# A change to a kernel

A Trainium2 kernel in raw Bass. Each change is traced through the code before it is run; then its result is given, and at the end why.

## The inputs

From the reference program:

~~~python
D_MODEL = 1024
BATCH = 1
SEQ = 256
DEPTH = 2
CHUNK = 64
D_HEAD = 64
QBLOCK = 128
ROPE_THETA = 10000.0
EPS = 1e-6
A_HEADS = 4
A_DV = 2 * D_HEAD
B_HEADS = 8
B_LOOKBACK = 8
B_BAND = (B_LOOKBACK + 1) * CHUNK
B_MAX_REL = 256
B_REL_SIZE = CHUNK + B_MAX_REL
C_HEADS = 4
C_DV = 2 * D_HEAD
N_BRANCH = 3
D_FF = 2816
A_QK = A_HEADS * 2 * D_HEAD
A_V = A_HEADS * A_DV
B_QKV = B_HEADS * D_HEAD
C_QK = C_HEADS * D_HEAD
C_V = C_HEADS * C_DV
SPLITS = (A_QK, A_QK, A_V, B_QKV, B_QKV, B_QKV, C_QK, C_QK, C_V, C_V, N_BRANCH * D_MODEL)
IN_COLS = sum(SPLITS)
DEPTH_2 = 1
GRID_W = 64
CTX_LEN = 256
D_MIX = D_MODEL
F_WIDTH = D_MIX // 4
N_FGROUPS = 4
FGROUP_DIM = F_WIDTH // N_FGROUPS
SSD_WIDTH = D_MIX - F_WIDTH
SSD_HEAD_DIM = 64
SSD_HEADS = SSD_WIDTH // SSD_HEAD_DIM
SSD_GROUPS = 4
HEADS_PER_GROUP = SSD_HEADS // SSD_GROUPS
D_STATE = 128
BC_WIDTH = SSD_GROUPS * D_STATE
CONV_DIM = SSD_WIDTH + 2 * BC_WIDTH
D_CONV = 7
CHUNK_2 = 128
XBC_OFF = F_WIDTH + SSD_WIDTH
def setup_inputs(seed=0):
    out = dict(first_inputs(seed))
    for name, value in second_inputs(seed + 1).items():
        if name != "x":
            out[name + "_2"] = value
    return out
def setup_inputs(seed=0):
    import zlib
    import numpy as np
    out = dict(_drawn_inputs(seed))
    spreads = {}
    factors = {'ffn1_norm': 3.332,
     'a_q_norm': 4.504,
     'a_k_norm': 4.52,
     'a_lambda_q1': 4.159,
     'a_subln': 4.328,
     'b_q_norm': 8.0,
     'b_k_norm': 8.0,
     'c_out_norm': 16.975,
     'ffn2_norm': 4.953,
     'b_ada_2': 13.679,
     'g_post_mix_2': 23.712,
     'g_post_ffn_2': 23.832,
     'conv_b_2': 46.529,
     'd_skip_2': 46.222,
     'g_ssd_2': 23.336,
     'a_lambda_q2': 3.685,
     'b_rel_bias': 3.731,
     'ctx_2': 8.0,
     'c_ctx_2': 7.156,
     'g_pre_mix_2': 7.481,
     'g_pre_ffn_2': 6.224,
     'a_log_2': 3.793}
    for name, (base, spread) in spreads.items():
        noise = np.random.default_rng([zlib.crc32(name.encode()), seed]).standard_normal(out[name].shape)
        drawn = base * np.exp(spread * noise) if base else spread * noise
        out[name] = __import__('jax').numpy.asarray(drawn.astype(out[name].dtype))
    for name, factor in factors.items():
        out[name] = (out[name] * factor).astype(out[name].dtype)
    return out
~~~

## The kernel

This version passes the check below. Parts that the changes do not touch are left out, as marked.

~~~python
import math
from contextlib import ExitStack
import numpy as np
import concourse.bass as bass
from concourse import mybir
F32 = mybir.dt.float32
F32R = mybir.dt.float32r
ALU = mybir.AluOpType
ACT = mybir.ActivationFunctionType
AX = mybir.AxisListType
P = 128
D = 1024
KT = D // P
S = 256
ST = S // P
# ... lines 16 to 20 left out
EPS = 1e-6
# ... lines 22 to 34 left out
WOUT20 = WIN20 + WIN2_SLABS
FFN30 = WOUT20 + 4
BLOCK2_SLABS = FFN30 + FFN_SLABS
N_SLABS = DEPTH * LAYER_SLABS + BLOCK2_SLABS
# ... lines 39 to 44 stand in the diff
def ada_of(f, i):
    return ADA_FFN * f + i - 2 if f < N_ADA // ADA_FFN and 2 <= i < 2 + ADA_FFN else None
# ... lines 47 to 49 left out
CHUNK_OF = {what: c for c, what in enumerate(ORDER)}
# ... lines 51 to 55 left out
    after = {}
# ... lines 57 to 79 left out
        self.eng, self.sem, self.n = eng, sem, 0
    def done(self, ins):
        self.n += 1
        ins.then_inc(self.sem, 1)
        self.eng.wait_ge(self.sem, self.n)
# ... lines 85 to 103 left out
XC = 6
# ... lines 105 to 109 left out
RB = 258
def build_program(nc, t):
    ctx = ExitStack()
    base = [1280]
    def at(name, shape, dtype, offset):
        return nc.alloc_sbuf_tensor_at(name, shape, dtype, offset=offset)
# ... lines 116 to 127 left out
    xT = sb("xT", [P, KT, S])
    gains_all = sb("gains_all", [P, 3 * DEPTH * KT])
    hhi0 = operand_base()
    hhi = sb("hhi", [P, KT, S], F32R)
    hlo = sb("hlo", [P, KT, S], F32R)
    ident = sb("ident", [P, P])
    ones = sb("ones", [P, P])
# ... lines 135 to 140 left out
    f0 = base[0]
# ... lines 142 to 152 left out
    rscale = sb("rscale", [P, RB])
# ... lines 154 to 156 left out
    a0 = base[0]
    qkA = sb("qkA", [P, ST, 2, 512])
    ada_rows = at("ada_rows", [P, 256], F32, a0)
    gx = at("gx", [P, 2, 512], F32, a0)
# ... lines 161 to 170 left out
    sq = at("sq", [P, KT, S], F32, t0)
# ... lines 172 to 181 left out
    v0 = base[0]
# ... lines 183 to 236 left out
    w1 = at("w1", [P, ST, 512], F32, h2)
# ... lines 238 to 242 left out
    assert d0 + 12288 == v0
    xdt = at("xdt", [P, ST, 2, 768], F32, v0)
    dA_rows = [[at(f"dA_rows{tt}{d}", [P, NH, P], F32, first) for d, first in enumerate(homes)]
# ... lines 246 to 251 stand in the diff
    small2 = at("small2", [P, 1000], F32, p0 + 4096)
    dtT = at("dtT", [P, S], F32, p0 + 8128)
    seg1 = p0 + 9152
    assert seg1 + 12288 <= e0 + 8192, (seg1, e0)
# ... lines 256 to 261 stand in the diff
        return small2[:, sm_at[0] - n:sm_at[0]]
    affn, gmix, gffn = part2(8), part2(8), part2(8)
# ... lines 264 to 268 left out
    ps = ctx.enter_context(nc.psum_tensor("ps", [P, 8, 512], F32))
    ps_flat = ps[:, :, :].rearrange("p b n -> p (b n)")
    def sem(name):
        return ctx.enter_context(nc.semaphore(name))
# ... lines 273 to 275 left out
    used = [sem(f"slab_used{s}") for s in range(NS)]
# ... lines 277 to 286 left out
    gx_ready, h_hi_ready, h_lo_ready, sq_ready = (sem(n) for n in ("gx_ready", "h_hi_ready", "h_lo_ready", "sq_ready"))
    ssum_done, var_ready, rsq_ready, r_ready = (sem(n) for n in ("ssum_done", "var_ready", "rsq_ready", "r_ready"))
    gate_scaled, gate_evac, sig_ready, hid_ready, hid_hi_ready, hid_lo_ready = (
        sem(n) for n in ("gate_scaled", "gate_evac", "sig_ready", "hid_ready", "hid_hi_ready", "hid_lo_ready"))
# ... lines 291 to 294 left out
    att_free = sem("att_free")
# ... lines 296 to 311 stand in the diff
        sem(n) for n in ("csq_ready", "csum_done", "cvar_ready", "crsq_ready", "crs_ready", "cnorm_ready", "cmod_ready"))
# ... lines 313 to 316 left out
        sem(n) for n in ("cdt_done", "csums_done", "h0_ready"))
    dt_abs, dt_exp, dt_u, dt_ln, a_exp, dA_ready = (sem(n) for n in ("dt_abs", "dt_exp", "dt_u", "dt_ln", "a_exp", "dA_ready"))
    sq2_ready, sum2_done, var2_ready, rsq2_ready = (sem(n) for n in ("sq2_ready", "sum2_done", "var2_ready", "rsq2_ready"))
# ... lines 320 to 323 left out
        sem(n) for n in ("base_ready", "conv_ready", "conv_low", "conv_sig", "conv_silu"))
# ... lines 325 to 337 stand in the diff
    TA, SA1, SA0, TB, WA, PVA, SB1, SB0, TC, WB1, PVB1, WB0, PVB0, SC, PVC, TYAB, TYC = range(NATT)
    def slab_used(eng, g):
        eng.wait_ge(used[PLACE[g] % NS], PLACE[g] // NS + 1)
    def ada_used(eng, a):
        eng.wait_ge(used[ADA_PLACE[a] % NS], ADA_PLACE[a] // NS + 1)
    def wait_chunk(eng, c):
        if c % 2 == 0 and c < 22:
# ... lines 345 to 350 stand in the diff
    @block.sync
    def _(sp):
        sp.dma_start(gains_all[:, :], t["gains"]).then_inc(gains_landed, 16)
        for j in range(4):
            sp.dma_start(xT[:, 2 * j:2 * j + 2, :], t["x"][:, 2 * j:2 * j + 2, :]).then_inc(x_landed[j], 16)
        loaded = [0]
        def load(g):
            while loaded[0] <= PLACE[g]:
                i = loaded[0]
                slot, n = i % NS, i // NS
                if n > 0:
                    sp.wait_ge(used[slot], n)
                sp.dma_start(raw[:, slot, :], t["w"][i]).then_inc(landed[slot], 16)
                loaded[0] += 1
        for l in range(DEPTH):
            first = l * LAYER_SLABS
            for pos in range(LAYER_SLABS):
                if pos == PROJ0 - 6:
                    at_least(sp, y_ready, 3 * l)
                    sp.dma_start(pv[:, :], t["pv"][l]).then_inc(pv_landed, 16)
                if pos == PROJ0 + 2:
                    at_least(sp, br_evac, 6 * l)
# ... lines 373 to 383 stand in the diff
        for j in range(4):
            sp.wait_ge(x_final, j + 1)
            sp.dma_start(t["out"][:, 2 * j:2 * j + 2, :], xT[:, 2 * j:2 * j + 2, :]).then_inc(out_stored, 16)
        sp.wait_ge(out_stored, 64)
    @block.gpsimd
    def _(pool):
        step = Steps(pool, pool_step)
        def cut_lo(g):
            slot = PLACE[g] % NS
            pool.wait_ge(hi_done[slot], SPLITS[g])
            for c in (slice(0, SLAB // 2), slice(SLAB // 2, SLAB)):
                ins = pool.tensor_tensor(wlo[:, slot, c], raw[:, slot, c], whi[:, slot, c].bitcast(F32), ALU.subtract)
            ins.then_inc(lo_done[slot], 1)
        def per_head(out, x, w):
            form = "p (h d) -> p h d"
            return pool.tensor_tensor(out.rearrange(form, d=64), x.rearrange(form, d=64),
                                      w.unsqueeze(2).to_broadcast([P, NH, 64]), ALU.mult)
        for n in range(NF3):
            for j in range(1, 4):
                pool.wait_ge(sq_ready, 4 * n + j + 1)
                ins = pool.tensor_tensor(sq[:, 0:2, :], sq[:, 0:2, :], sq[:, 2 * j:2 * j + 2, :], ALU.add)
                if j < 3:
# ... lines 406 to 412 stand in the diff
                step.done(ins)
                for k in range(1, 4):
                    ins = pool.tensor_tensor(csq[:, 0:2, :], csq[:, 0:2, :], csq[:, 2 * k:2 * k + 2, :], ALU.add)
                    if k < 3:
                        step.done(ins)
# ... lines 418 to 423 left out
        for j in range(4):
            pool.wait_ge(hc_hi_ready, j + 1)
            c = slice(2 * j, 2 * j + 2)
            pool.tensor_tensor(hlo[:, c, :], ctxT[:, c, :], hhi[:, c, :].bitcast(F32), ALU.subtract).then_inc(hc_lo_ready, 1)
        cut_lo(CTX0)
        cut_lo(CTX0 + 1)
        for j in range(N_CTX):
# ... lines 431 to 433 left out
            for h in range(2):
                c = 2 * j + h
                if 1 <= c <= 10:
                    cols = slice(h * S, (h + 1) * S)
                    dst = cxs_t[:, c - 1, :] if c <= XC else cb_t[:, c - 1 - XC, :]
# ... lines 439 to 446 left out
        b2 = BLOCK2_0
# ... lines 448 to 451 left out
        for p in range(5, WOUT20):
            for j in (2 * (p - 5), 2 * (p - 5) + 1):
                pool.wait_ge(conv_sig, j + 1)
                dst = xs_t[:, j, :] if j < XC else b_t[:, j - XC, :] if j < 10 else c_t[:, j - 10, :]
                pool.tensor_tensor(dst, pre[:, j % 3, :], cex[:, j % 3, :], ALU.mult).then_inc(conv_silu, 1)
# ... lines 457 to 475 left out
        for j in range(3):
            if j == 2:
                cut_lo(b2 + WOUT20 + 2)
            pool.wait_ge(z_sig, j + 1)
# ... lines 480 to 487 stand in the diff
        def cut_hi(g):
            if N_SLABS <= g < CTX0:
                return
            slot = PLACE[g] % NS
            act.wait_ge(landed[slot], 16 * (PLACE[g] // NS + 1))
            act.activation(whi[:, slot, :], raw[:, slot, :], ACT.Copy).then_inc(hi_done[slot], 1)
# ... lines 494 to 507 left out
        def ada_evacuate(a, bank):
            ada_used(act, a)
            at_least(act, mods_summed, a)
            act.activation(ada_rows[:, :], ps[:, bank, 0:256], ACT.Copy).then_inc(rows_evac, 1)
        def token_rsqrt(n, width):
            act.wait_ge(var_ready, n + 1)
            step.done(act.activation(rsq0[:, 0:width], var[:, 0:width], ACT.Ln))
            act.activation(rsq0[:, 0:width], rsq0[:, 0:width], ACT.Exp, scale=-0.5).then_inc(rsq_ready, 1)
        def softplus_exp(v):
            act.wait_ge(dt_abs, v + 1)
            act.activation(du[v], dabs[v], ACT.Exp, scale=-1.0).then_inc(dt_exp, 1)
        def softplus_ln(v):
            act.wait_ge(dt_u, v + 1)
            act.activation(dln[v], dabs[v], ACT.Ln).then_inc(dt_ln, 1)
        def ffn(g0, f):
# ... lines 523 to 525 left out
            def hidden_hi(i):
# ... lines 527 to 529 left out
                act.activation(hid_hi[i % 2][:, :, :], t_hid[:, :], ACT.Copy).then_inc(hid_hi_ready, 1)
            def ctx_half(j):
                return slice(S if j == 0 else 0, S if j == N_CTX - 1 else 2 * S)
            def ctx_conv(i):
# ... lines 534 to 537 left out
                if j is not None:
# ... lines 539 to 543 left out
                    act.activation(cpre[:, j % 2, cols], ps[:, bank, cols], ACT.Copy).then_inc(cpre_evac, 1)
# ... lines 545 to 557 left out
            def ctx_tokens(i):
# ... lines 559 to 563 left out
                for h in range(2):
                    c = 2 * j + h
                    if 1 <= c <= 10:
                        q = c - 1 if c <= XC else c - 1 - XC
                        dst = (cxs_tok if c <= XC else cb_tok)[:, :, q * P:(q + 1) * P]
# ... lines 569 to 573 left out
            if f == 3:
                act.wait_ge(cmod_ready, 1)
                slab_used(act, g0 - 1)
                for j in range(4):
                    c = slice(2 * j, 2 * j + 2)
                    act.activation(hhi[:, c, :], ctxT[:, c, :], ACT.Copy).then_inc(hc_hi_ready, 1)
            cut_hi(g0 + 5)
            for i in range(1, FI):
# ... lines 582 to 584 left out
                if f == 2 and i == 1:
                    act.wait_ge(cvar_ready, 1)
                    step.done(act.activation(crsq[:, :], cvar[:, :], ACT.Ln))
                    act.activation(crsq[:, :], crsq[:, :], ACT.Exp, scale=-0.5).then_inc(crsq_ready, 1)
# ... lines 589 to 599 left out
        act.dma_start(ones[:, :], t["ones"]).then_inc(ones_landed, 16)
        for dst, src in ((ident, "ident"), (rope_cos, "rope_cos"),
                         (rope_sin, "rope_sin"), (decay, "decay")):
# ... lines 603 to 608 left out
        for l in range(DEPTH):
# ... lines 610 to 633 left out
            def group(g):
                slab_used(act, m + 2 * g + 1)
                for tt in range(ST):
                    ins = act.activation(group_out[g](tt), ps[:, 2 * (g % 2) + tt, :], ACT.Identity,
                                         scale=rscale[:, S + tt:S + tt + 1])
                ins.then_inc(proj_evac, 1)
            def head_squares(qk, dst, g):
                act.wait_ge(proj_evac, NGRP * l + g)
                act.activation(dst, qk[:, :, :, :].rearrange("p t c n -> p (t c n)"), ACT.Square).then_inc(head_sq, 1)
            def small_rsqrt(k, width):
                act.wait_ge(stats_ready, 4 * l + k + 1)
                step.done(act.activation(small[:, 32:32 + width], small[:, 0:width], ACT.Ln))
                act.activation(small[:, 32:32 + width], small[:, 32:32 + width], ACT.Exp,
                               scale=-0.5).then_inc(stats_rsq, 1)
            def evacuate(stage, dst, banks, first=2048):
                act.wait_ge(att_full, l * NATT + stage + 1)
                act.activation(dst, ps_flat[:, first:first + banks], ACT.Copy).then_inc(att_free, 1)
            def exps(k, score):
                act.wait_ge(max_ready, 4 * l + k + 1)
# ... lines 653 to 656 left out
                ins.then_inc(exps_ready, 1)
# ... lines 658 to 728 left out
            act.activation(yT_hi[:, 0:8, :], ps_flat[:, 2048:4096], ACT.Copy).then_inc(yT_hi_ready, 1)
# ... lines 730 to 737 left out
            act.activation(yT_hi[:, 8:12, :], ps_flat[:, 2048:3072], ACT.Copy).then_inc(yT_hi_ready, 1)
            cut_hi(m + 36)
            cut_hi(m + 37)
            for half in range(2):
                act.wait_ge(m_ready, 2 * l + half + 1)
                act.activation(m_hi[:, 4 * half:4 * half + 4, :], merged[:, 4 * half:4 * half + 4, :],
                               ACT.Copy).then_inc(m_hi_ready, 1)
# ... lines 745 to 754 left out
            token_rsqrt(n + 2, S)
            ffn(m, 2 * l + 1)
# ... lines 757 to 763 stand in the diff
            act.wait_ge(x_ready, 4 * NF3 - 3 + j)
            act.activation(sq[:, 2 * j:2 * j + 2, :], xT[:, 2 * j:2 * j + 2, :], ACT.Square).then_inc(sq2_ready, 1)
        cut_hi(b2 + 3)
        rsqrt2(0)
        cut_hi(b2 + 4)
# ... lines 769 to 775 left out
        for d in range(2):
            src = ps[:, 4 + 2 * d:6 + 2 * d, :].rearrange("p b (g n) -> p (b g) n", n=S)[:, :, 0:192]
# ... lines 778 to 793 left out
        def tokens(q):
            act.wait_ge(tok_done, q + 1)
            dst = xs_tok[:, :, 2 * q * P:(2 * q + 2) * P] if q < 3 else b_tok[:, :, 2 * (q - 3) * P:(2 * q - 4) * P]
            act.activation(dst.rearrange("p t (c n) -> p c t n", n=P), ps[:, 6, :].rearrange("p (c t n) -> p c t n", t=ST, n=P),
                           ACT.Copy).then_inc(tok_ready, 1)
        def seg_exps(v):
# ... lines 800 to 802 left out
                ins = act.activation(seg[2 * tt + d][:, 4 * n:4 * n + 4, :], ps[:, 4 + d, :].rearrange("p (h n) -> p h n", n=P),
                                     ACT.Exp)
# ... lines 805 to 812 stand in the diff
            if c in (9, 11, 13, 16, 18):
# ... lines 814 to 816 left out
            if kind == "dt":
                wait_chunk(act, c)
                act.activation(dtT[0:24, :], ps[0:24, c % 4, 0:S], ACT.Copy).then_inc(dtT_ready, 1)
# ... lines 820 to 827 left out
            else:
                wait_chunk(act, c)
# ... lines 830 to 837 stand in the diff
                conv_sigmoid(NCONV - 1)
                z_sigmoid(0)
        cut_hi(b2 + WOUT20 + 3)
# ... lines 841 to 843 left out
        act.activation(hhi[:, 0:2, :], u_t[:, :, :], ACT.Copy).then_inc(ycat_hi_ready, 1)
        for j in range(XC // 2):
            act.wait_ge(y_gated, j + 1)
            act.activation(sq[:, 2 * j:2 * j + 2, :], z_t[:, 2 * j:2 * j + 2, :], ACT.Square).then_inc(sq2_ready, 1)
        rsqrt2(1)
        for j in range(1, 4):
            act.wait_ge(y_normed, j)
# ... lines 851 to 864 stand in the diff
            act.activation(hhi[:, k, :], gx[:, k // 2 % 2, k % 2 * S:(k % 2 + 1) * S], ACT.Identity,
                           bias=mods[:, 3 * KT + k, 0:1]).then_inc(hx_hi_ready, 1)
        cut_hi(b2 + FFN30 + 3)
        ffn(b2 + FFN30, 2 * DEPTH)
        for j in range(4):
# ... lines 870 to 873 left out
            act.activation(sq[:, 2 * j:2 * j + 2, :], ps[:, j, :], ACT.Square).then_inc(sq2_ready, 1)
        rsqrt2(4)
    @block.tensor
    def _(pe):
# ... lines 878 to 907 left out
        def block3(out, slot, b, hi, lo, start, stop, skip=False):
            w_hi, w_lo = (w[:, slot, b * P:(b + 1) * P] for w in (whi, wlo))
            pe.matmul(out, w_hi, hi, start=start, stop=False, skip_group_check=skip)
            pe.matmul(out, w_lo, hi, start=False, stop=False, skip_group_check=skip)
            return pe.matmul(out, w_hi, lo, start=False, stop=stop, skip_group_check=skip)
# ... lines 913 to 925 left out
        def ffn(g0, f, n, h_hi, h_lo):
# ... lines 927 to 943 left out
            def ctx_first(i):
                bank = 6 - 2 * (i % 2)
                j = ctx_of(f, i)
                if j is not None:
# ... lines 948 to 950 left out
                    for c in range(1 if j == N_CTX - 1 else 2):
                        for k in range(KT):
                            ins = block3(ps[:, bank, c * S:(c + 1) * S], slot, c * KT + k, hhi[:, k, :], hlo[:, k, :],
                                         start=(k == 0), stop=(k == KT - 1))
# ... lines 955 to 961 stand in the diff
                    for q, terms in enumerate(sums):
                        for t_, (lhs, rhs) in enumerate(terms):
                            ins = pe.matmul(ps[:, bank, 12 * q:12 * q + 12], lhs, rhs, start=(t_ == 0), stop=(t_ == len(terms) - 1))
                    ins.then_inc(csums_done, 1)
            def ctx_second(i):
# ... lines 967 to 974 left out
                if 0 <= j < N_CTX:
# ... lines 976 to 979 left out
                    for h in range(2):
                        c = 2 * j + h
                        if 1 <= c <= 10:
                            src = cxs_t[:, c - 1, :] if c <= XC else cb_t[:, c - 1 - XC, :]
# ... lines 984 to 996 left out
            for j in range(4):
                pe.wait_ge(h_lo_ready, 4 * n + j + 1)
# ... lines 999 to 1055 left out
        for l in range(DEPTH):
# ... lines 1057 to 1059 left out
            def group(g):
                if g >= 2:
                    pe.wait_ge(proj_evac, NGRP * l + g - 1)
                for half in range(2):
                    slot = weights(m + PROJ0 + 2 * g + half)
                    for kk in range(4):
                        k = 4 * half + kk
                        if g == 0 and kk % 2 == 0:
                            pe.wait_ge(h_lo_ready, 4 * (n + 1) + k // 2 + 1)
# ... lines 1069 to 1240 left out
        def sums2(k, count, bank, src, waits):
            for j in range(count):
                if j % 2 == 0:
                    pe.wait_ge(sq2_ready, waits[j // 2])
                ins = pe.matmul(ps[:, bank, 0:S], ones[:, :], src[:, j, :], start=(j == 0), stop=(j == count - 1))
            ins.then_inc(sum2_done, 1)
        b2 = BLOCK2_0
# ... lines 1248 to 1261 left out
        def projected(c, ins):
            if c % 2 == 0 and c < 22:
                ins.then_inc(proj2_done, 1)
            else:
                ins.then_inc(used[PLACE[b2 + c // 2] % NS], 1)
        for j in range(4):
            pe.wait_ge(hx_lo_ready, j + 1)
            if j == 0:
                pe.wait_ge(var2_ready, 1)
# ... lines 1271 to 1286 left out
        def segments(v):
# ... lines 1288 to 1294 left out
            for d in range(2):
                out = ps[:, 4 + d, :].rearrange("p (h n) -> p h n", n=P)
                ins = pe.matmul(out, ident_r[:, :], mask_r[:, d, :].unsqueeze(1).to_broadcast([P, 4, P]), start=False, stop=True)
            ins.then_inc(seg_done, 1)
        def tokens(q):
# ... lines 1300 to 1306 stand in the diff
                for tt in range(ST):
                    ins = pe.transpose(ps[:, 6, (2 * c + tt) * P:(2 * c + tt + 1) * P], src[:, tt * P:(tt + 1) * P], ident[:, :])
            ins.then_inc(tok_done, 1)
        for c in range(4, 23):
# ... lines 1311 to 1330 left out
            if c == 5:
                pe.wait_ge(uz_evac, 2)
                pe.wait_ge(h0_ready, 1)
                for tt in range(ST):
# ... lines 1335 to 1350 stand in the diff
                pe.wait_ge(seg_exp, 6)
                for d in range(2):
# ... lines 1353 to 1397 left out
        def wout(q, first, last):
            slot = weights(b2 + WOUT20 + q) if first == 0 else PLACE[b2 + WOUT20 + q] % NS
            for c in range(2):
# ... lines 1401 to 1408 stand in the diff
        wout(1, 0, 2)
        sums2(1, XC, 3, sq[:, :, :], [5, 6, 7])
        wout(2, 0, 2)
# ... lines 1412 to 1420 stand in the diff
    def _(dve):
        step = Steps(dve, dve_step)
        done = step.done
        def tt_(out, a, b, op):
            return dve.tensor_tensor(out, a, b, op)
        def newton(v, r0, s, out):
            done(dve.scalar_tensor_tensor(s, r0, -0.5, r0, ALU.mult, ALU.mult))
            done(tt_(s, s, v, ALU.mult))
            return dve.scalar_tensor_tensor(out, s, 1.5, r0, ALU.add, ALU.mult)
        def cut_lo(g):
            if N_SLABS <= g < CTX0:
                return
            slot = PLACE[g] % NS
            dve.wait_ge(hi_done[slot], SPLITS[g])
            tt_(wlo[:, slot, :], raw[:, slot, :], whi[:, slot, :].bitcast(F32), ALU.subtract).then_inc(lo_done[slot], 1)
        def token_scale(n, width):
# ... lines 1437 to 1441 left out
            newton(var[:, 0:width], rsq0[:, 0:width], rsq1[:, 0:width], rscale[:, 0:width]).then_inc(r_ready, 1)
# ... lines 1443 to 1448 left out
        def low(n, j):
# ... lines 1450 to 1453 left out
            ins.then_inc(h_lo_ready, 1)
# ... lines 1455 to 1463 left out
        def add_ffn(g0, f):
            def update(j):
# ... lines 1466 to 1469 left out
                x2 = xT[:, 2 * j:2 * j + 2, :].rearrange("p a b -> p (a b)")
                dve.scalar_tensor_tensor(x2, ps[:, j, :], 0.5, x2, ALU.mult, ALU.add).then_inc(x_ready, 1)
            return update
        b_ada = vec2("b_ada").unsqueeze(2).to_broadcast([P, 6 * KT, 2])
        conv_w = vec2("conv_w").rearrange("p (c k) -> p c k", k=TAPS)
        conv_b = vec2("conv_b")
# ... lines 1476 to 1482 stand in the diff
            t24 = "p (t n) -> p t n"
            done(tt_(dv[v].rearrange(t24, n=24), src.rearrange(t24, n=24), vec2("dt_bias").unsqueeze(1).to_broadcast([P, 2, 24]),
                     ALU.add))
            dve.scalar_tensor_tensor(dabs[v], dv[v], -1.0, dv[v], ALU.mult, ALU.max).then_inc(dt_abs, 1)
        def dt_plus(v):
            dve.wait_ge(dt_exp, v + 1)
            dve.tensor_scalar(dabs[v], du[v], 1.0, None, ALU.add).then_inc(dt_u, 1)
        def dt_final(v):
# ... lines 1491 to 1501 left out
            dve.scalar_tensor_tensor(dA[v].rearrange(t24, n=24), dt_[v].rearrange(t24, n=24), -1.0,
                                     aexp.unsqueeze(1).to_broadcast([P, 2, 24]), ALU.mult, ALU.mult).then_inc(dA_ready, 1)
        def ctx_conv(j, h):
            c = 2 * j + h
            if 1 <= c <= 10:
# ... lines 1507 to 1510 left out
                src, dst = cpre[:, j % 2, cols], cpost[:, j % 2, cols]
# ... lines 1512 to 1519 left out
        def ffn(g0, f):
            r2b = rscale[:, 0:S].unsqueeze(1).to_broadcast([P, 2, S])
            pair = "p (a b) -> p a b"
# ... lines 1523 to 1545 left out
            for i in range(1, FI):
# ... lines 1547 to 1565 left out
                if f == 2 and i == 2:
# ... lines 1567 to 1570 left out
                    newton(cvar[:, :], crsq[:, :], cstep[:, :], crs[:, :]).then_inc(crs_ready, 1)
# ... lines 1572 to 1579 left out
                    dt_final(0)
                if f == 3 and i == 8:
# ... lines 1582 to 1588 stand in the diff
                    done(dve.tensor_scalar(affn, mods[:, 4 * KT:5 * KT, 0], 1.0, None, ALU.add))
                    tt_(affn, affn, vec2("g_pre_ffn"), ALU.mult)
                    tt_(gmix, mods[:, 2 * KT:3 * KT, 0], vec2("g_post_mix"), ALU.mult)
# ... lines 1592 to 1598 left out
        for l in range(DEPTH):
# ... lines 1600 to 1606 left out
            if l == 1:
                dve.wait_ge(csum_done, 1)
                dve.tensor_scalar(cvar[:, :], ps[:, 7, S:2 * S], 1.0 / D, EPS, ALU.mult, ALU.add).then_inc(cvar_ready, 1)
            if l == 0:
# ... lines 1611 to 1617 left out
                tt_(sel[:, :], sel[:, :], ident[:, 96:128], ALU.add).then_inc(c_ready, 1)
# ... lines 1619 to 1633 left out
            dve.tensor_reduce(lam_v, prod, AX.X, ALU.add).then_inc(lam_ready, 1)
# ... lines 1635 to 1646 left out
            def small_rsqrt(k, width, scale):
                dve.wait_ge(step.sem, step.n)
# ... lines 1649 to 1693 left out
            def score_max(k, stage, score, keys, bias):
                dve.wait_ge(att_full, l * NATT + stage + 1)
                src = ps_flat[:, 2048:2048 + 8 * keys].rearrange("p (m n) -> p m n", m=8)
# ... lines 1697 to 1741 left out
            def gate_scale(k):
                slab_used(dve, m + GATE0 - PROJ0 + k)
                r2b = rscale[:, 0:S].unsqueeze(1).to_broadcast([P, 2, S])
# ... lines 1745 to 1757 left out
            tt_(ya4, ya4, vec("subln").unsqueeze(1).to_broadcast([P, 8, P]), ALU.mult).then_inc(y_ready, 1)
# ... lines 1759 to 1761 left out
            dve.wait_ge(exps_ready, 4 * l + 4)
# ... lines 1763 to 1804 left out
            def transposed_lo(j, a, b):
                dve.wait_ge(yT_hi_ready, 2 * l + j + 1)
# ... lines 1807 to 1844 left out
            def add_mixer(j):
                slab_used(dve, wout0 + j)
                x2 = xT[:, 2 * j:2 * j + 2, :].rearrange("p a b -> p (a b)")
                tt_(x2, x2, ps[:, (j + 2) % 4, :], ALU.add).then_inc(x_ready, 1)
# ... lines 1849 to 1863 left out
        b2 = BLOCK2_0
        update = add_ffn(DEPTH * LAYER_SLABS - FFN_SLABS, 2 * DEPTH - 1)
# ... lines 1866 to 1883 stand in the diff
                k = 2 * j + c
                dve.wait_ge(hx_hi_ready, count + k + 1)
                ins = dve.scalar_tensor_tensor(hlo[:, k, :], gx[:, j % 2, c * S:(c + 1) * S], mods[:, first + k, 0:1],
# ... lines 1887 to 1902 stand in the diff
                        for v in (ps[:, CHUNK_OF["conv", j] % 4, 0:S], pre[:, j % 3, :]))
            for d in (-3, -2, -1, 1, 2, 3):
                lo, hi = max(0, -d), ROW - max(0, d)
                ins = dve.scalar_tensor_tensor(dst[:, :, lo:hi], src[:, :, lo + d:hi + d], conv_w[:, j, mid + d:mid + d + 1],
                                               dst[:, :, lo:hi], ALU.mult, ALU.add)
# ... lines 1908 to 1916 left out
        for j in range(NCONV):
# ... lines 1918 to 1926 left out
            if j in (3, 6):
# ... lines 1928 to 1934 stand in the diff
                ins.then_inc(rows_ready, 1)
# ... lines 1936 to 1945 left out
        for d in range(2):
            h1 = hstate[:, d, 1, :].rearrange("p (g n) -> p g n", n=192)
            src = ps[:, 4 + 2 * d:6 + 2 * d, :].rearrange("p b (g n) -> p (b g) n", n=S)[:, :, 0:192]
# ... lines 1949 to 1971 left out
        def ycat_low(j, src):
            dve.wait_ge(ycat_hi_ready, j + 1)
            tt_(hlo[:, 2 * j:2 * j + 2, :], src, hhi[:, 2 * j:2 * j + 2, :].bitcast(F32), ALU.subtract).then_inc(ycat_lo_ready, 1)
        ycat_low(0, u_t[:, :, :])
        dve.wait_ge(y_done, 1)
        for j in range(XC // 2):
# ... lines 1978 to 1983 left out
            tt_(y2, y2, xs_t[:, 2 * j:2 * j + 2, :], ALU.mult).then_inc(y_gated, 1)
        dve.wait_ge(y_gated, XC // 2)
        norm2(1, 3, 768)
        for j in range(XC // 2):
# ... lines 1988 to 1990 left out
            ins.then_inc(y_normed, 1)
# ... lines 1992 to 1994 left out
        def gated_add(banks, gate, signal):
            for j in range(4):
                for k in (2 * j, 2 * j + 1):
                    ins = dve.scalar_tensor_tensor(gated[:, k, :], ps_flat[:, 512 * banks + k * S:512 * banks + (k + 1) * S],
                                                   gate[:, k:k + 1], r2[:, 0:S], ALU.mult, ALU.mult)
# ... lines 2000 to 2010 stand in the diff
        norm2(4, 6, D)
        gated_add(0, gffn, x_final)
# ... lines 2013 to 2056 left out
def lay_out(a):
# ... lines 2058 to 2094 left out
    scale = 1.0 / math.sqrt(S * 64)
# ... lines 2096 to 2123 left out
~~~

## The check

Each version is built for the chip and then run in the instruction-level simulator with its race detector on. The run must end, and the outputs must be finite and agree with the reference within bounds. A version can fail by a data race, a semaphore race, a deadlock, NaN or inf, wrong values, a read of memory that it has not written, or a refusal by the build. The simulator fills memory that was never written with NaN and refuses most reads of bytes that still belong to an earlier tile.

## Change 1, to the kernel above

~~~diff
--- before.py
+++ after.py
@@ -39,6 +39,7 @@
 NS = 5
 BLOCK2_0 = DEPTH * LAYER_SLABS
 NF3 = 3 * DEPTH
+SUMS2 = (1, 2, 3, 5, 6)
 N_ADA = 24
 ADA_FFN = 8
 FFN_AT = (0, FFN20, LAYER_SLABS, LAYER_SLABS + FFN20, BLOCK2_0 + FFN30)
@@ -246,6 +247,9 @@
                for tt, homes in enumerate(((v0, v0 + 6144), (xw0, dft0)))]
     c_t = at("c_t", [P, NG, S], F32, v0 + 12288)
     gated = at("gated", [P, KT, S], F32, v0)
+    mix_g = at("mix_g", [P, KT, S], F32, v0)
+    mix_xg = at("mix_xg", [P, KT, S], F32, v0 + 8192)
+    mix_gsq = at("mix_gsq", [P, KT, S], F32, a0 + 4096)
     p0 = v0 + 16384
     cb_tok = at("cb_tok", [P, ST, 512], F32, p0)
     b_tok = at("b_tok", [P, ST, 512], F32, p0)
@@ -256,6 +260,8 @@
     seg = [at(f"seg{j}", [P, NH, P], F32, first) for j, first in enumerate((seg0, f0, seg1, seg1 + 6144))]
     u_t = at("u_t", [P, 2, S], F32, f0 + 6144)
     var2, rsqa, rsqb, r2 = (at(name, [P, S], F32, f0 + 1024 * j) for j, name in enumerate(("var2", "rsqa", "rsqb", "r2")))
+    r3 = at("r3", [P, S], F32, f0 + 5120)
+    x_var = rscale[:, 0:S]
     sm_at = [0]
     def part2(n):
         sm_at[0] += n
@@ -296,16 +302,16 @@
     gsig_scaled, gsig_done = sem("gsig_scaled"), sem("gsig_done")
     stats_ready, stats_rsq = sem("stats_ready"), sem("stats_rsq")
     qk_ready = sem("qk_ready")
-    max_ready, exps_ready, w_ready, pT_ready = (sem(n) for n in ("max_ready", "exps_ready", "w_ready", "pT_ready"))
+    max_ready, exps_ready, w_ready = (sem(n) for n in ("max_ready", "exps_ready", "w_ready"))
     lam_ready, lam_exp = sem("lam_ready"), sem("lam_exp")
     cg_low, cg_sig = sem("cg_low"), sem("cg_sig")
     y_ready = sem("y_ready")
-    yT_hi_ready, yT_lo_ready = sem("yT_hi_ready"), sem("yT_lo_ready")
+    yT_hi_ready = sem("yT_hi_ready")
     br_evac = sem("br_evac")
     m_ready, m_hi_ready, m_lo_ready = sem("m_ready"), sem("m_hi_ready"), sem("m_lo_ready")
     dve_step = sem("dve_step")
     act_step = sem("act_step")
-    tables_landed, ctx_landed = sem("tables_landed"), sem("ctx_landed")
+    block2_landed = sem("block2_landed")
     c_low, c_sig, c_ready = sem("c_low"), sem("c_sig"), sem("c_ready")
     mods_evac, mods_summed, rows_evac = sem("mods_evac"), sem("mods_summed"), sem("rows_evac")
     csq_ready, csum_done, cvar_ready, crsq_ready, crs_ready, cnorm_ready, cmod_ready = (
@@ -325,13 +331,15 @@
     uz_evac, z_low, z_sig, z_silu = sem("uz_evac"), sem("z_low"), sem("z_sig"), sem("z_silu")
     masks_ready, sums_done, rows_ready, tail_ready = (sem(n) for n in ("masks_ready", "sums_done", "rows_ready", "tail_ready"))
     seg_done, seg_exp = sem("seg_done"), sem("seg_exp")
-    dft1_done, w1_ready, dft2_done, dft_ready = (sem(n) for n in ("dft1_done", "w1_ready", "dft2_done", "dft_ready"))
+    dft_done, dft_evac = sem("dft_done"), sem("dft_evac")
     tok_done, tok_ready = sem("tok_done"), sem("tok_ready")
     wx_ready, xw_ready, hdec_ready, xdt_ready = (sem(n) for n in ("wx_ready", "xw_ready", "hdec_ready", "xdt_ready"))
     states_done, h1_ready = sem("states_done"), sem("h1_ready")
     cb_done, seg_ready, yoff_done, yoff_ready, y_done = (
         sem(n) for n in ("cb_done", "seg_ready", "yoff_done", "yoff_ready", "y_done"))
-    y_gated, y_normed, x_mixed = sem("y_gated"), sem("y_normed"), sem("x_mixed")
+    y_gated, y_normed = sem("y_gated"), sem("y_normed")
+    out_gated, out_gsq, out_folded = (sem(n) for n in ("out_gated", "out_gsq", "out_folded"))
+    out_half, xg_ready = sem("out_half"), sem("xg_ready")
     ycat_hi_ready, ycat_lo_ready = sem("ycat_hi_ready"), sem("ycat_lo_ready")
     block = ctx.enter_context(nc.Block())
     NATT = 17
@@ -345,6 +353,8 @@
             eng.wait_ge(proj2_done, c // 2 + 1)
         else:
             slab_used(eng, BLOCK2_0 + WIN20 + c // 2)
+    def out_tile(k):
+        return ps[:, 4 + k // 2, k % 2 * S:(k % 2 + 1) * S] if k < KT - 1 else ps[:, 0, 0:S]
     def vec2(name):
         a, b = PC[name]
         return pc[:, a:b]
@@ -373,11 +383,11 @@
                     sp.dma_start(relbias[:, :, :], t["relbias"][l]).then_inc(bias_landed, 16)
                 if l == 0 and pos == FFN20 + 8:
                     for dst, src in ((ctxT, "ctx"), (pc, "pc")):
-                        sp.dma_start(dst.ap(), t[src]).then_inc(ctx_landed, 16)
+                        sp.dma_start(dst.ap(), t[src]).then_inc(block2_landed, 16)
                 if l == DEPTH - 1 and pos == FFN20 + 8:
                     sp.wait_ge(m_ready, 2 * DEPTH)
                     for dst, src in ((dft_tok, "dft_tok"), (dft_chan, "dft_chan"), (tri, "tri")):
-                        sp.dma_start(dst.ap(), t[src]).then_inc(tables_landed, 16)
+                        sp.dma_start(dst.ap(), t[src]).then_inc(block2_landed, 16)
                 load(first + pos)
         for pos in range(BLOCK2_SLABS):
             load(BLOCK2_0 + pos)
@@ -406,7 +416,7 @@
                     step.done(ins)
             ins.then_inc(sq_added, 1)
             if n == 2:
-                pool.wait_ge(ctx_landed, 32)
+                pool.wait_ge(block2_landed, 16 * 2)
                 for k in range(4):
                     v = ctxT[:, 2 * k:2 * k + 2, :]
                     ins = pool.tensor_tensor(csq[:, 2 * k:2 * k + 2, :], v, v, ALU.mult)
@@ -480,8 +490,6 @@
             v = z_t[:, 2 * j:2 * j + 2, :]
             pool.tensor_tensor(v, v, zex[:, :, :], ALU.mult).then_inc(z_silu, 1)
         cut_lo(b2 + WOUT20 + 3)
-        for pos in range(FFN30, FFN30 + 2):
-            cut_lo(b2 + pos)
     @block.scalar
     def _(act):
         step = Steps(act, act_step)
@@ -757,7 +765,7 @@
         b2 = BLOCK2_0
         def rsqrt2(k):
             act.wait_ge(var2_ready, k + 1)
-            step.done(act.activation(rsqa[:, :], var2[:, :], ACT.Ln))
+            step.done(act.activation(rsqa[:, :], x_var if k == 0 else var2[:, :], ACT.Ln))
             act.activation(rsqa[:, :], rsqa[:, :], ACT.Exp, scale=-0.5).then_inc(rsq2_ready, 1)
         cut_hi(b2 + 2)
         for j in range(4):
@@ -805,8 +813,8 @@
             ins.then_inc(seg_exp, 1)
         for c, (kind, j) in enumerate(ORDER):
             if c == 6:
-                act.wait_ge(dft1_done, 1)
-                act.activation(w1[:, :, :], ps_flat[:, 2048:3072], ACT.Copy).then_inc(w1_ready, 1)
+                act.wait_ge(dft_done, 1)
+                act.activation(w1[:, :, :], ps_flat[:, 2048:3072], ACT.Copy).then_inc(dft_evac, 1)
             if c == 9:
                 act.wait_ge(sums_done, 1)
                 act.activation(tail_x, ps[:, 7, 128:224], ACT.Exp).then_inc(tail_ready, 1)
@@ -830,8 +838,8 @@
                 dst = u_t[:, j, :] if j < 2 else z_t[:, j - 2, :]
                 act.activation(dst, ps[:, c % 4, 0:S], ACT.Copy).then_inc(uz_evac, 1)
             if c == 7:
-                act.wait_ge(dft2_done, 1)
-                act.activation(u_t[:, :, :], ps[:, 6, :], ACT.Copy).then_inc(dft_ready, 1)
+                act.wait_ge(dft_done, 2)
+                act.activation(u_t[:, :, :], ps[:, 6, :], ACT.Copy).then_inc(dft_evac, 1)
             if c % 2 == 1 and 1 <= c // 2:
                 cut_hi(b2 + c // 2 + 4)
             if c == 19:
@@ -851,14 +859,28 @@
             act.activation(hhi[:, 2 * j:2 * j + 2, :], z_t[:, 2 * j - 2:2 * j, :], ACT.Copy).then_inc(ycat_hi_ready, 1)
         cut_hi(b2 + WOUT20 + 4)
         cut_hi(b2 + WOUT20 + 5)
-        for j in range(4):
+        def out_gate(k, src):
+            act.activation(mix_g[:, k, :], src, ACT.Identity, scale=gmix[:, k:k + 1]).then_inc(out_gated, 1)
+        def out_gate_square(k, src):
+            act.activation(mix_gsq[:, k, :], src, ACT.Square, scale=gmix[:, k:k + 1]).then_inc(out_gsq, 1)
+        for j in range(3):
             slab_used(act, b2 + WOUT20 + j)
-            act.activation(sq[:, 2 * j:2 * j + 2, :], ps[:, 4 + j, :], ACT.Square).then_inc(sq2_ready, 1)
+            for k in (2 * j, 2 * j + 1):
+                out_gate(k, out_tile(k))
+            act.activation(sq[:, 2 * j:2 * j + 2, :], ps[:, 4 + j, :], ACT.Square).then_inc(sq2_ready, 2)
+            for k in (2 * j, 2 * j + 1):
+                out_gate_square(k, out_tile(k))
+            if j == 1:
+                cut_hi(b2 + FFN30 + 2)
+        act.wait_ge(out_half, 1)
+        out_gate(6, out_tile(6))
+        act.activation(sq[:, 6, :], out_tile(6), ACT.Square).then_inc(sq2_ready, 1)
+        out_gate_square(6, out_tile(6))
+        slab_used(act, b2 + WOUT20 + 3)
+        act.activation(sq[:, 7, :], out_tile(7), ACT.Square).then_inc(sq2_ready, 1)
+        out_gate(7, out_tile(7))
+        out_gate_square(7, out_tile(7))
         rsqrt2(2)
-        cut_hi(b2 + FFN30 + 2)
-        for j in range(4):
-            act.wait_ge(x_mixed, 1 + j)
-            act.activation(sq[:, 2 * j:2 * j + 2, :], xT[:, 2 * j:2 * j + 2, :], ACT.Square).then_inc(sq2_ready, 1)
         rsqrt2(3)
         for k in range(KT):
             act.wait_ge(gx_ready, k + 1)
@@ -955,7 +977,7 @@
                     ins.then_inc(used[slot], 1)
                 if i == 8:
                     pe.wait_ge(dA_ready, 1)
-                    pe.wait_ge(tables_landed, 16 * 3)
+                    pe.wait_ge(block2_landed, 16 * 5)
                     f_, b_ = slice(0, 12), slice(12, 24)
                     sums = (((GT, dAc[0][:, f_]), (ones[:, :], dAc[1][:, f_])), ((LT, dAc[0][:, b_]),),
                             ((GT, dAc[1][:, f_]),), ((LT, dAc[1][:, b_]), (ones[:, :], dAc[0][:, b_])))
@@ -1300,7 +1322,7 @@
             pe.wait_ge(conv_silu, 2 * q + 2)
             at_least(pe, tok_ready, q)
             if q == 0:
-                pe.wait_ge(dft_ready, 1)
+                pe.wait_ge(dft_evac, 2)
             for c in range(2):
                 j = 2 * q + c
                 src = xs_t[:, j, :] if j < XC else b_t[:, j - XC, :]
@@ -1335,16 +1357,16 @@
                     for ch in range(2):
                         ins = pe.matmul(ps[:, 4 + tt, ch * S:(ch + 1) * S], u_t[:, ch, tt * P:(tt + 1) * P], dft_chan[:, :, :],
                                         start=True, stop=True)
-                ins.then_inc(dft1_done, 1)
+                ins.then_inc(dft_done, 1)
             if c == 7:
-                pe.wait_ge(w1_ready, 1)
+                pe.wait_ge(dft_evac, 1)
                 for ch in range(2):
                     for tt in range(ST):
                         for part in range(2):
                             ins = pe.matmul(ps[:, 6, ch * S:(ch + 1) * S],
                                             w1[:, tt, ch * S + part * P:ch * S + (part + 1) * P], dft_tok[:, tt, part, :],
                                             start=(tt == 0 and part == 0), stop=(tt == 1 and part == 1))
-                ins.then_inc(dft2_done, 1)
+                ins.then_inc(dft_done, 1)
             if c == 20:
                 pe.wait_ge(tok_ready, 5)
                 pe.wait_ge(xw_ready, 2)
@@ -1401,8 +1423,10 @@
                 for k in range(first, last):
                     if q == 0 and c == 0 and k % 2 == 0:
                         pe.wait_ge(ycat_lo_ready, k // 2 + 1)
-                    ins = block3(ps[:, 4 + q, c * S:(c + 1) * S], slot, c * KT + k, hhi[:, k, :], hlo[:, k, :],
-                                 start=(c == 0 and k == 0), stop=(k == KT - 1), skip=True)
+                    ins = block3(out_tile(2 * q + c), slot, c * KT + k, hhi[:, k, :], hlo[:, k, :],
+                                 start=(k == 0 and (c == 0 or q == 3)), stop=(k == KT - 1), skip=True)
+                if q == 3 and c == 0 and last == KT:
+                    ins.then_inc(out_half, 1)
             if last == KT:
                 ins.then_inc(used[slot], 1)
         wout(0, 0, 2)
@@ -1412,9 +1436,16 @@
         wout(3, 0, 2)
         for q in range(4):
             wout(q, 2, KT)
-        sums2(2, KT, 3, sq[:, :, :], [8, 9, 10, 11])
-        pe.wait_ge(x_mixed, 1)
-        sums2(3, KT, 3, sq[:, :, :], [12, 13, 14, 15])
+        three = ((3, sq), (1, mix_gsq), (2, mix_xg))
+        for v, (bank, src) in enumerate(three):
+            pe.wait_ge(out_folded, 2 * v + 2)
+            for j in range(2):
+                pe.matmul(ps[:, bank, 0:S], ones[:, :], src[:, j, :], start=(j == 0), stop=False)
+        for v, (bank, src) in enumerate(three):
+            for k in (6, 7):
+                pe.wait_ge((sq2_ready, out_gsq, xg_ready)[v], (7 if v == 0 else 0) + k + 1)
+                ins = pe.matmul(ps[:, bank, 0:S], ones[:, :], src[:, k, :], start=False, stop=(k == 7))
+            ins.then_inc(sum2_done, 1)
         ffn(BLOCK2_0 + FFN30, 2 * DEPTH, NF3, hhi, hlo)
         sums2(4, KT, 6, sq[:, :, :], [16, 17, 18, 19])
     @block.vector
@@ -1476,7 +1507,7 @@
         mid = TAPS // 2
         def modulation(first, last):
             m = slice(first, last)
-            dve.wait_ge(ctx_landed, 32)
+            dve.wait_ge(block2_landed, 16 * 2)
             dve.wait_ge(mods_evac, last // 2)
             done(tt_(mods[:, m, :], mods_raw[:, m, :], b_ada[:, m, :], ALU.add))
         def dt_value(v, src):
@@ -1582,7 +1613,7 @@
                     dve.wait_ge(tail_ready, 1)
                     tt_(wc, tail_c, dt_[0], ALU.mult).then_inc(wx_ready, 1)
                 if f == 3 and i == 9:
-                    dve.wait_ge(tables_landed, 16 * 3)
+                    dve.wait_ge(block2_landed, 16 * 5)
                     dve.tensor_copy(ident_r[:, :], ident[:, :])
                     dve.tensor_scalar(mask_r[:, :, :], tri[:, 2:4, :], -2.0 ** 100, None, ALU.mult).then_inc(masks_ready, 1)
                     modulation(2 * KT, 6 * KT)
@@ -1866,18 +1897,19 @@
         for j in range(4):
             update(j)
         def norm2_start(k, bank, channels):
-            dve.wait_ge(sum2_done, k + 1)
-            dve.tensor_scalar(var2[:, :], ps[:, bank, 0:S], 1.0 / channels, EPS, ALU.mult, ALU.add).then_inc(var2_ready, 1)
+            v = x_var if k == 0 else var2[:, :]
+            dve.wait_ge(sum2_done, SUMS2[k])
+            dve.tensor_scalar(v, ps[:, bank, 0:S], 1.0 / channels, EPS, ALU.mult, ALU.add).then_inc(var2_ready, 1)
         def norm2_end(k):
             dve.wait_ge(rsq2_ready, k + 1)
-            done(newton(var2[:, :], rsqa[:, :], rsqb[:, :], r2[:, :]))
+            done(newton(x_var if k == 0 else var2[:, :], rsqa[:, :], rsqb[:, :], (r3 if k == 3 else r2)[:, :]))
         def norm2(k, bank, channels):
             norm2_start(k, bank, channels)
             norm2_end(k)
-        def x_scaled(j, gain, signal):
+        def x_scaled(j, gain, signal, r):
             for c in range(2):
                 k = 2 * j + c
-                dve.scalar_tensor_tensor(gx[:, j % 2, c * S:(c + 1) * S], xT[:, k, :], gain[:, k:k + 1], r2[:, :],
+                dve.scalar_tensor_tensor(gx[:, j % 2, c * S:(c + 1) * S], xT[:, k, :], gain[:, k:k + 1], r[:, :],
                                          ALU.mult, ALU.mult).then_inc(signal, 1)
         def hx_low(j, first, count, signal):
             for c in range(2):
@@ -1887,16 +1919,15 @@
                                                hhi[:, k, :].bitcast(F32), ALU.add, ALU.subtract)
             ins.then_inc(signal, 1)
         def modulated(gain, first, n, scaled, signal):
-            x_scaled(0, gain, scaled)
-            x_scaled(1, gain, scaled)
+            x_scaled(0, gain, scaled, r2)
+            x_scaled(1, gain, scaled, r2)
             for j in range(4):
                 hx_low(j, first, KT * n, signal)
                 if j < 2:
                     dve.wait_ge(signal, (4 * NF3 if n else 0) + j + 1)
-                    x_scaled(j + 2, gain, scaled)
+                    x_scaled(j + 2, gain, scaled, r2)
         norm2(0, 0, D)
         modulated(amix[:, :, 0], 0, 0, xr_ready, hx_lo_ready)
-        dve.memset(rscale[:, :], 1.0)
         def conv(j):
             dve.wait_ge(base_ready, j + 1)
             src, dst = (v.rearrange("p (r n) -> p r n", n=ROW)
@@ -1928,7 +1959,7 @@
                 tt = int(j == 6)
                 if tt:
                     dve.wait_ge(states_done, 1)
-                    dve.wait_ge(dft2_done, 1)
+                    dve.wait_ge(dft_done, 2)
                 for d in range(2):
                     per_head = dA[1][:, 24 * tt + 12 * d:24 * tt + 12 * d + 12].unsqueeze(2).to_broadcast([P, NH, P])
                     ins = tt_(dA_rows[tt][d][:, :, :], tri[:, d, :].unsqueeze(1).to_broadcast([P, NH, P]), per_head, ALU.mult)
@@ -2000,11 +2031,55 @@
                 done(ins)
                 x2 = xT[:, 2 * j:2 * j + 2, :]
                 tt_(x2, x2, gated[:, 2 * j:2 * j + 2, :], ALU.add).then_inc(signal, 1)
-        norm2(2, 3, D)
-        gated_add(4, gmix, x_mixed)
-        dve.wait_ge(x_mixed, 4)
-        norm2(3, 3, D)
-        modulated(affn, 3 * KT, 1, gx_ready, h_lo_ready)
+        pair = "p a b -> p (a b)"
+        def gated_x(k, n):
+            dve.wait_ge(out_gated, k + n)
+            tt_(mix_xg[:, k:k + n, :], xT[:, k:k + n, :], mix_g[:, k:k + n, :], ALU.mult).then_inc(xg_ready, n)
+        def fold(src, j, signal, n, last):
+            dve.wait_ge(signal, n)
+            ins = tt_(src[:, 0:2, :], src[:, 0:2, :], src[:, 2 * j:2 * j + 2, :], ALU.add)
+            if last:
+                ins.then_inc(out_folded, 2)
+            else:
+                done(ins)
+        cut_lo(BLOCK2_0 + FFN30)
+        gated_x(0, 2)
+        cut_lo(BLOCK2_0 + FFN30 + 1)
+        gated_x(2, 2)
+        fold(sq, 1, sq2_ready, 7 + 4, False)
+        fold(mix_gsq, 1, out_gsq, 4, False)
+        fold(mix_xg, 1, xg_ready, 4, False)
+        gated_x(4, 2)
+        fold(sq, 2, sq2_ready, 7 + 6, True)
+        fold(mix_gsq, 2, out_gsq, 6, True)
+        fold(mix_xg, 2, xg_ready, 6, True)
+        gated_x(6, 1)
+        norm2_start(2, 3, D)
+        gated_x(7, 1)
+        norm2_end(2)
+        dve.wait_ge(sum2_done, SUMS2[3])
+        done(tt_(rsqb[:, :], ps[:, 1, 0:S], r2[:, :], ALU.mult))
+        done(dve.scalar_tensor_tensor(rsqb[:, :], ps[:, 2, 0:S], 2.0, rsqb[:, :], ALU.mult, ALU.add))
+        done(tt_(rsqb[:, :], rsqb[:, :], r2[:, :], ALU.mult))
+        dve.scalar_tensor_tensor(var2[:, :], rsqb[:, :], 1.0 / D, x_var, ALU.mult, ALU.add).then_inc(var2_ready, 1)
+        r2b = r2[:, :].unsqueeze(1).to_broadcast([P, 2, S])
+        def mix_scale(j):
+            g = mix_g[:, 2 * j:2 * j + 2, :]
+            return tt_(g, g, r2b, ALU.mult)
+        def mix_add(j):
+            x2 = xT[:, 2 * j:2 * j + 2, :]
+            return tt_(x2, x2, mix_g[:, 2 * j:2 * j + 2, :], ALU.add)
+        done(mix_scale(0))
+        done(mix_add(0))
+        norm2_end(3)
+        for j in range(4):
+            x_scaled(j, affn, gx_ready, r3)
+            if j < 3:
+                done(mix_scale(j + 1))
+            hx_low(j, 3 * KT, KT, h_lo_ready)
+            if j < 3:
+                done(mix_add(j + 1))
+        dve.memset(rscale[:, :], 1.0)
         cut_lo(BLOCK2_0 + FFN30 + 2)
         cut_lo(BLOCK2_0 + FFN30 + 3)
         ffn(BLOCK2_0 + FFN30, 2 * DEPTH)
~~~

### Trace

1. Hunks in diff order.
- `SUMS2 = (1, 2, 3, 5, 6)`: targets for `sum2_done`.
- `mix_g` at v0, `mix_xg` at v0+8192, `mix_gsq` at a0+4096, 8192 bytes each.
- `r3` at f0+5120, and `x_var` as a name for `rscale[:, 0:S]`.
- Semaphores: `block2_landed` replaces two, `dft_done`/`dft_evac` replace four, `pT_ready`, `yT_lo_ready` and `x_mixed` go, and five `out_*`/`xg_ready` names arrive.
- `out_tile`: tiles 0 to 6 in banks 4 to 7, tile 7 in bank 0.
- SP, Pool, PE and DVE: waits on `block2_landed` of 32 and 80.
- Pool drops `cut_lo` of FFN30 and FFN30+1; DVE takes them.
- ACT: `rsqrt2(0)` reads `x_var`; a new output section gates and squares.
- PE: the `wout` start flags, `out_half`, and three sums in banks 3, 1, 2.
- DVE: the norm helpers, `x_scaled` with an r argument, a new tail, and the `rscale` memset moved.

2. `block2_landed`. Can a table DMA help meet a wait for 32? The tables are issued only after `sp.wait_ge(m_ready, 2 * DEPTH)`, that is 4. The last `m_ready` comes from DVE in layer 1. Before it, DVE runs `dve.wait_ge(csum_done, 1)`, which follows Pool's csq, which follows Pool's own wait for 32. At that time only ctx and pc have been issued, so 32 means both have landed in full. The wait for 80 needs all five DMAs. This closes.

3. `dft_done` and `dft_evac`. PE increments at c==5 and c==7. ACT waits 1 at c==6 and 2 at c==7. PE waits `dft_evac` 1 before the second stage, and `tokens(0)` waits 2. DVE waits 2. Each semaphore has one producer, in order.

4. `sq2_ready`. Four from `rsqrt2(0)` squares, three from y, giving 7. The output adds 2+2+2, giving 13, then 14 and 15. The final squares give 16 to 19, and `sums2(4, ...)` waits [16, 17, 18, 19]. The folds wait 11 and 13, matching tiles 0-3 and 0-5. PE waits 7+6+1 = 14 and 15. The counts agree.

5. Increments of 2. `then_inc(sq2_ready, 2)`, `out_folded` by 2 and `xg_ready` by n are on compute instructions. The Trainium skill's overview lists "compute semaphores by 1". No printed compute line in the passing code adds more. Whether the builder refuses is not shown, so this stays a small risk.

6. `out_folded`. DVE folds sq, mix_gsq and mix_xg with last=True in that order: 2, 4, 6. PE waits 2v+2: 2, 4, 6. First folds use `done(ins)`, so the second fold reads a completed sum. Tiles 0,1 then hold 0+2+4 and 1+3+5; PE adds 6 and 7. The sum is complete.

7. `sum2_done`. Sums 0 and 1 give 1 and 2, the three give 3, 4, 5, and the last gives 6. `norm2_start(2)` waits 3. Does PE need `gated_x(7, 1)` before count 3? No: PE's `out_folded` waits need `xg_ready` only up to 6, and v=0 then waits `sq2_ready` up to 15. DVE then runs `gated_x(7, 1)`, `xg_ready` reaches 8, and v=2 finishes at 5. `norm2_end(2)` waits ACT's `rsqrt2(2)`, which follows `var2_ready` 3. No cycle.

8. PSUM start flags. For q<3, c==0 k==0 clears the bank and c==1 overwrites where bits are clear. The PSUM page allows this for disjoint columns. For q==3, tile 6 starts bank 7 and tile 7 starts bank 0, each on its own. Sums in banks 3, 1, 2 each start once, and their interleaving crosses no bank.

9. Bank sharing. ACT reads tile 6 in bank 7 after `out_half` while PE writes bank 0: separate. Bank 0 is started in `wout(3, 0, 2)`, issued after `sums2(1, ...)`, whose wait on `sq2_ready` 7 follows `y_gated` 3. Exactly where y sits is left out, but any DVE read behind `y_gated` has ended. DVE reads bank 3 after count 3 while PE writes 1 and 2. Banks 1 and 2 are read after count 5. The FFN matmuls wait for `h_lo_ready`, after all those reads.

10. Buffers. `mix_xg` covers v0+8192 to v0+16384, overlapping xdt and c_t. ACT and DVE write the new tiles after `slab_used` of wout slab 0, which needs all of ycat and so all y work. `gmix` lies in `small2` from p0+4096 = v0+20480, clear. `mix_gsq` spans a0+4096 to a0+12288; gx ends at a0+4096. Where t0 and thus `sq` lies is left out. `r3` fills f0+5120 to 6144: var2 to r2 end at 4096 and u_t begins at 6144; seg1 is dead.

11. Does `x_var` survive? `newton` writes only s and out. The passing version set `rscale` to 1.0 before the convolutions and relied on it in the last FFN, so no later tile overwrites it. The new square sum is x_var + (2·r2·Σxg + r2²·Σg²)/D, exactly the four DVE lines, with EPS once. xT does not change between.

12. The tail. `mix_add(0)` is done before `x_scaled(0)`; `mix_add(j+1)` is done before `x_scaled(j+1)`. With j=2, gx half 0 is overwritten after `hx_low(0)` waited `hx_hi_ready` 10 and after two later `done` waits. `modulated` had an explicit wait here; the done chain replaces it. With j=3, half 1 is covered by `mix_add(3)`. `h_lo_ready` still rises four times, and `gx_ready` eight.

13. Weight splits. ACT cuts FFN30 and FFN30+1 before the output loop, FFN30+2 after `slab_used` of WOUT20+1, the slab five places earlier. DVE's `cut_lo` waits `hi_done`. Pool's earlier low parts in those slots are separated by `used`. No hang.

14. The moved memset. `dve.memset(rscale[:, :], 1.0)` is now followed by two `cut_lo` calls and the FFN, whose `r2b` reads `rscale`. Does a wait order the write before the read? The slab 0 matmuls need `h_lo_ready` and the low part of FFN30, both before the memset, so PE's signal alone proves nothing. The two cuts increment `lo_done` after the memset; slabs 2 and 3 carry it. The first read's wait is in left-out lines. The Vector page measures that one intervening DVE op removes the stale read on the chip, and two full-width ops stand between. Values should hold; a strict detector could still object.

15. Weighing. Counts, banks, algebra and order all close. The open points are the memset's same-engine edge (a possible data race), the increments of 2, and the unseen t0. The riskiest access that closes is bank 0 for tile 7, closed by `sums2(1, XC, 3, sq[:, :, :], [5, 6, 7])` before `wout(3, 0, 2)`. The forecast is a pass, with a data race as runner-up.

Verdict before the run: it passes the check (chance of passing: 66 in 100).

### Result

The version failed with a data race.

~~~text
RaceCondition: Single-core race (core 0)
READ(rscale_74) without proper synchronization with prior op WRITE(rscale_74) which is DVE instruction #1258, but this READ is only synchronized with DVE instructions through #1257.
Prior Instruction I-19171 : DVE Memset out=[dt.float32@rscale_74_set:[[258, 128], [1, 258]]] mode=Const constant=1065353216 
Current Instruction I-19177 : DVE TensorTensor wait:S[slab_used3]>=52 out=[dt.float32@t_gate_64_set:[[512, 128], [1, 512]]] in=[dt.float32@ps_set+2048:[[4096, 128], [1, 512]], dt.float32@rscale_74_set:[[258, 128], [0, 2], [1, 256]]] op=AluOpType.mult  update:S[gate_evac]++1
~~~

## Why change 1 failed

Another version passed the same check. Against the failing version:

~~~diff
--- before.py
+++ after.py
@@ -2079,7 +2079,7 @@
             hx_low(j, 3 * KT, KT, h_lo_ready)
             if j < 3:
                 done(mix_add(j + 1))
-        dve.memset(rscale[:, :], 1.0)
+        done(dve.memset(rscale[:, :], 1.0))
         cut_lo(BLOCK2_0 + FFN30 + 2)
         cut_lo(BLOCK2_0 + FFN30 + 3)
         ffn(BLOCK2_0 + FFN30, 2 * DEPTH)
~~~

The new tail ends with the loop of `x_scaled`, `hx_low` and `mix_add`, then a bare `dve.memset(rscale[:, :], 1.0)`, two `cut_lo` calls and the FFN, whose `r2b` reads `rscale[:, 0:S]`. The message names the pair: the memset, DVE #1258, and a TensorTensor into `t_gate` that waits only `slab_used3` >= 52. That increment comes from PE. Its matmuls depend on DVE through `h_lo_ready`, last raised by `hx_low` just before the memset, which fits "only synchronized with DVE instructions through #1257". The two later `cut_lo` calls do signal after the memset, but the slab waited for evidently does not depend on them; the message shows this, while the wait's own line is left out. The deciding rule comes from the message: program order on DVE does not count as synchronization.

In the kernel before the change, the same memset stood before the convolutions, with many completed DVE steps before this FFN. The repair's `done(...)` increments `dve_step` and waits for it, so the ordering is really established. On a chip the fault is probably harmless: the VectorE page measured that one intervening DVE op removes the stale read, and two `cut_lo` ops stand between. The page still does not treat DRAIN as a fence, and this version was not run on a chip.

The trace in hindsight. Step 14 reached the right pair and even found that PE's signal "alone proves nothing", then closed with "Values should hold; a strict detector could still object". It assumed that the page's intervening-op measurement mattered to a check that runs a race detector. The printed code already showed the gap: the memset carries neither `then_inc` nor `done`, `h_lo_ready` precedes it, and only slabs FFN30+2 and FFN30+3 are signalled after it. The neighbouring code wraps its own same-engine dependences, such as `done(mix_scale(0))`, in `done`.

Step 15 ranked this as a mere runner-up. Step 5's worry about increments of 2 does not hold for the check: the passing version keeps them. Step 12 miscounted: three `done` waits, not two, stand between `hx_low(0)` and the third `x_scaled`; its conclusion is unaffected. Step 1 lists SP among the engines that wait on `block2_landed`, but SP's changed lines only attach its increments to the DMAs; the waits are on Pool, PE and DVE.

To carry over. When a DVE write is moved close to a DVE read of the same buffer, find the semaphore increment, on the write itself or on a later DVE compute instruction, that the read's wait depends on, or an explicit drain between the two. A signal from PE counts only if what PE waited for was raised after the write, and intervening DVE ops do not satisfy the race detector.
